# A change to a kernel

A Trainium2 kernel in raw Bass. Each change is traced through the code before it is run; then its result is given, and at the end why.

## The inputs

From the reference program:

~~~python
D_MODEL = 1024
BATCH = 1
SEQ = 256
DEPTH = 2
GRID_W = 64
CTX_LEN = 256
N_MIXERS = 2
N_POOL_LAYERS = (DEPTH + 1) // 2
N_DELTA_LAYERS = DEPTH // 2
NORM_EPS = 1e-6
POOL_WINDOWS = (2, 4, 8, 16)
N_POOL_GROUPS = 4
POOL_GROUP = D_MODEL // N_POOL_GROUPS
DN_HEADS = 8
DN_HEAD_DIM = D_MODEL // DN_HEADS
DN_CONV = 5
DN_CHUNK = 64
PEER_HEADS = 8
PEER_KEY_DIM = 256
PEER_N_KEYS = 128
PEER_N_EXPERTS = PEER_N_KEYS ** 2
PEER_TOPK = 16
PEER_BLOCK = 128
kernel_name = "hybrid_pool_deltanet_peer_dit"
_drawn_inputs = setup_inputs
def setup_inputs(seed: int = 0) -> dict:
    key = jax.random.key(seed)
    ks = jax.random.split(key, 24)
    D = D_MODEL
    f32 = jnp.float32
    nrm = lambda k, shape, s: jax.random.normal(k, shape, f32) * s
    dt = jnp.exp(jax.random.uniform(ks[13], (N_DELTA_LAYERS, 2, DN_HEADS), f32,
                                    minval=float(np.log(1e-3)), maxval=float(np.log(1e-1))))
    return {
        "x": nrm(ks[0], (BATCH, SEQ, D), 1.0),
        "c": nrm(ks[1], (BATCH, D), 1.0),
        "ctx": nrm(ks[2], (BATCH, CTX_LEN, D), 1.0),
        "c_ctx": nrm(ks[3], (D,), 1.0),
        "mod_w": nrm(ks[4], (DEPTH, D, 6 * D), 0.5 * D ** -0.5),
        "mod_b": nrm(ks[5], (DEPTH, 6 * D), 0.02),
        "norm1_g": 1.0 + nrm(ks[6], (DEPTH, D), 0.02),
        "norm2_g": 1.0 + nrm(ks[7], (DEPTH, D), 0.02),
        "pool_w": nrm(ks[8], (N_POOL_LAYERS, N_POOL_GROUPS, POOL_GROUP, POOL_GROUP), POOL_GROUP ** -0.5),
        "pool_scale": 1.0 + nrm(ks[9], (N_POOL_LAYERS, D), 0.1),
        "dn_w_in": nrm(ks[10], (N_DELTA_LAYERS, D, 4 * D + 4 * DN_HEADS), D ** -0.5),
        "dn_conv_w": nrm(ks[11], (N_DELTA_LAYERS, DN_CONV, 3 * D), DN_CONV ** -0.5),
        "dn_a_log": jnp.log(jax.random.uniform(ks[12], (N_DELTA_LAYERS, 2, DN_HEADS), f32, minval=1.0, maxval=16.0)),
        "dn_dt_bias": dt + jnp.log(-jnp.expm1(-dt)),
        "dn_norm_g": 1.0 + nrm(ks[14], (N_DELTA_LAYERS, DN_HEAD_DIM), 0.02),
        "dn_w_out": nrm(ks[15], (N_DELTA_LAYERS, D, D), D ** -0.5),
        "peer_wq": nrm(ks[16], (DEPTH, D, PEER_HEADS * PEER_KEY_DIM), D ** -0.5),
        "peer_keys": nrm(ks[17], (DEPTH, PEER_HEADS, 2, PEER_N_KEYS, PEER_KEY_DIM // 2), (PEER_KEY_DIM // 2) ** -0.5),
        "peer_u": nrm(ks[18], (DEPTH, PEER_N_EXPERTS, D), D ** -0.5),
        "peer_v": nrm(ks[19], (DEPTH, PEER_N_EXPERTS, D), 0.5),
        "final_g": 1.0 + nrm(ks[20], (D,), 0.02),
    }
def setup_inputs(seed=0):
    import zlib
    import numpy as np
    out = dict(_drawn_inputs(seed))
    spreads = {}
    factors = {'ctx': 3.055,
     'c_ctx': 4.378,
     'norm1_g': 4.146,
     'norm2_g': 3.287,
     'dn_norm_g': 8.0,
     'final_g': 2.952}
    for name, (base, spread) in spreads.items():
        noise = np.random.default_rng([zlib.crc32(name.encode()), seed]).standard_normal(out[name].shape)
        drawn = base * np.exp(spread * noise) if base else spread * noise
        out[name] = __import__('jax').numpy.asarray(drawn.astype(out[name].dtype))
    for name, factor in factors.items():
        out[name] = (out[name] * factor).astype(out[name].dtype)
    return out
~~~

## The kernel

This version passes the check below. Parts that the changes do not touch are left out, as marked.

~~~python
from contextlib import ExitStack
import numpy as np
import concourse.bass as bass
import concourse.mybir as mybir
F32 = mybir.dt.float32
F32R = mybir.dt.float32r
BF16 = mybir.dt.bfloat16
U32 = mybir.dt.uint32
ACT = mybir.ActivationFunctionType
ALU = mybir.AluOpType
AX = mybir.AxisListType
P = 128
D = 1024
NC = D // P
T = 256
DEPTH = 2
GRID_W = 64
ROWS = T // GRID_W
EPS = 1e-6
WINDOWS = (2, 4, 8, 16)
HEADS = 8
TOPK = 16
NKEYS = 128
NT = T // P
NQ = 2 * HEADS
NE = NKEYS
NMOD = 6 * NC
MOD_RING = 8
GRP = 512
N_GRP = 6 * D // GRP
NIN = 4 * NC
OCTET, QUAD = 8, 4
N_OCT = T // OCTET
ACT_GATED = 3
RING = 4
AHEAD = 2
L0 = NQ + 2 * NE
W_IN = L0
W_OUT = L0 + NIN
L1 = L0 + NIN + NC
NBLOCKS = L1 + L0
RECTS = [(0, 1), (1, 2), (2, 4), (4, 8), (8, 16)]
RECTS = [(lo, hi, TOPK // (lo + 1)) for lo, hi in RECTS]
PAIRS = [n for lo, hi, n in RECTS for a in range(lo, hi)]
PAIRS[8:] = [1] * 8
OFF = [sum(PAIRS[:a]) for a in range(TOPK)]
NCAND = sum(PAIRS)
TAIL = 8
def build(nc, a, out):
    ctx = ExitStack()
    with ctx:
        def sb(name, shape, dt=F32):
            return ctx.enter_context(nc.sbuf_tensor(name, shape, dt))
        def sem(name):
            return ctx.enter_context(nc.semaphore(name))
        buf = sb("buf", [P, NE, T])
        h_hi = sb("h_hi", [P, NC, T], F32R)
        h_lo = sb("h_lo", [P, NC, T], F32R)
        raw_all = sb("raw", [P, RING, NC, P])
        raw = [raw_all[:, i] for i in range(RING)]
        hi = [sb(f"hi{i}", [P, NC, P], F32R) for i in range(RING)]
        lo = [sb(f"lo{i}", [P, NC, P], F32R) for i in range(RING)]
        mods = sb("mods", [P, DEPTH, NMOD, 2])
        ident = sb("ident", [P, P])
        iota = sb("iota", [P, P])
        eps = sb("eps", [P, 1])
        pmark = sb("pmark", [P, 1])
        table = sb("table", [P, 16])
        gated1 = sb("gated1", [P, 16, P])
        iota_b = sb("iota_b", [P, P], BF16)
        one = sb("one", [P, 1])
        eps_q = sb("eps_q", [P, 1])
        fin_g2 = sb("fin_g2", [P, NC])
# ... lines 74 to 77 left out
        def region(block, shape, dt=F32):
            n = int(np.prod(shape))
            if dt == BF16:
                n //= 2
            v = flat[:, block * T:block * T + n]
            if dt != F32:
                v = v.bitcast(dt)
            names = "abc"[:len(shape)]
            if len(shape) > 1:
                v = v.rearrange(f"p ({' '.join(names)}) -> p {' '.join(names)}",
                                **{c: s for c, s in zip(names[1:], shape[1:])})
            return v
        def at(off, *shape):
            v = flat[:, off:off + int(np.prod(shape))]
            if len(shape) > 1:
                names = "abc"[:len(shape)]
                v = v.rearrange(f"p ({' '.join(names)}) -> p {' '.join(names)}",
                                **{c: s for c, s in zip(names[1:], shape[1:])})
            return v
# ... lines 97 to 123 left out
        WT1, X, BE, E, ET, K_t, KG0, V_t, WT0, U0 = work
        o_acc = region(40, (HEADS, T))
        WT = [WT0, WT1]
        U_t = [U0, at(19456, HEADS, P)]
        KG = [KG0, gated1[:, 0:HEADS, :]]
        QG = [at(13312, HEADS, P), gated1[:, HEADS:, :]]
        AE = [[at(12288 + 512 * q, 4, P) for q in range(2)],
              [g4[q][:, :, :].rearrange("p b t -> p (b t)").rearrange("p (a b) -> p a b", a=4) for q in range(2)]]
        BODIES = [(i // 4, (i // 2) % 2 if i % 2 == 0 else 1 - (i // 2) % 2, i % 2) for i in range(8)]
        M_CUM, M_CHUNK, M_SEG, M_STRICT, M_INCL, M_LEV = 0, 2, 3, 5, 7, 9
# ... lines 134 to 137 left out
        qT = region(96, (NQ, T))
        sc = region(112, (2 * HEADS, 2, NKEYS))
        pY = ctx.enter_context(nc.psum_tensor("pY", [P, 4, 512], F32))
        pS_pair = ctx.enter_context(nc.psum_tensor("pS", [P, 2, 512], F32))
        pG_pair = ctx.enter_context(nc.psum_tensor("pG", [P, 2, 512], F32))
        pS = [pS_pair[:, i] for i in range(2)]
# ... lines 144 to 148 left out
        lo_ready = sem("lo_ready")
        block_done = sem("block_done")
        evacuated = sem("evacuated")
# ... lines 152 to 177 left out
        picksT = sem("picksT")
        e_masked = sem("e_masked")
        e_first = sem("e_first")
        parts_ready = sem("parts_ready")
        first_ready = sem("first_ready")
        rows_gated = sem("rows_gated")
        onehot = sem("onehot")
        gates_mm = sem("gates_mm")
        gated = sem("gated")
        w_hi = sem("w_hi")
        w_lo = sem("w_lo")
        res_in = sem("res_in")
        h_in = sem("h_in")
        out_done = sem("out_done")
        fin_ready = sem("fin_ready")
        def halves(v, *shape):
            names = "abcd"[:len(shape)]
            return v.bitcast(BF16).rearrange(f"p ({' '.join(names)}) -> p {' '.join(names)}", **dict(zip(names[1:], shape[1:])))
        raw_flat = raw_all[:, :, :, :].rearrange("p r c e -> p (r c e)")
        hots = [halves(gated1[:, :, :].rearrange("p a b -> p (a b)"), 4, OCTET, P),
                halves(raw_flat[:, 2 * D:4 * D], 4, OCTET, P)]
        first_rows = halves(raw_flat[:, 0:D], 2, OCTET, P)
        pairs = halves(raw_flat[:, D:2 * D], 4, T, 2)
        i1p, i2p = pairs[:, 0], pairs[:, 1]
        g_pairs = [pairs[:, 2], pairs[:, 3], halves(gT[:, :], T, 2)]
        bank_pair = [pG_pair, pS_pair]
        def mod_slot(j):
            if j < RING:
                return raw[j][:, :, :].rearrange("p c e -> p (c e)").rearrange("p (c e) -> p c e", c=2)
            return region(44 + 4 * j, (2, GRP))
        picks = [g4[i // 2][:, :, :].rearrange("p b t -> p (b t)")[:, (i % 2) * T:(i % 2 + 1) * T] for i in range(3)]
        g_left = g4[1][:, :, :].rearrange("p b t -> p (b t)")[:, T:2 * T]
        U_ROUTE = RING * 2 * HEADS
        NEG = -3.0e38
# ... lines 212 to 241 left out
        e0 = sem("e0")
# ... lines 243 to 259 left out
        KD = 2 * L0
        NKV = 2 * HEADS
# ... lines 262 to 264 left out
        class Chain:
            def __init__(self, eng, s):
                self.eng, self.s, self.n, self.base = eng, s, 0, None
            def loop(self, i, per):
                self.base, self.i, self.per, self.start = self.n, i, per, self.n
            def end(self, trips):
                assert self.n - self.base == self.per, (self.n - self.base, self.per)
                self.n, self.base = self.base + self.per * trips, None
            def link(self, ins):
                self.mark(ins)
                self.wait()
            def mark(self, ins):
                self.n += 1
                ins.then_inc(self.s, 1)
            def wait(self):
                self.eng.wait_ge(self.s, self.n if self.base is None else self.i * self.per + self.n)
        @block.sync
        def _(sp):
            for dst, src in ((small[:, 0:2 * NC], a["cT"]), (ident[:, :], a["ident"]),
                             (small[:, 16:16 + DEPTH * NMOD], a["mod_bT"]),
                             (small[:, 112:112 + 2 * DEPTH * NC], a["gainT"]),
                             (small[:, 144:144 + NC], a["pool_scaleT"])):
                sp.dma_start(dst, src).then_inc(consts_in, 16)
            def adaln_weights(n0, n1):
                with sp.Fori(0, n1 - n0) as n:
                    for j in range(MOD_RING):
                        sp.wait_ge(mod_done, MOD_RING * n + (MOD_RING * n0 + j + 1))
                        sp.dma_start(mod_slot(j), a["mod_wT"][bass.ds(MOD_RING * n + (MOD_RING * n0 + j), 1)]
                                     .rearrange("o p c e -> p (o c) e")).then_inc(mod_in[j], 16)
            adaln_weights(0, 3)
            for dst, src in ((res[0], a["xT"]), (res[1], a["ctxT"]), (counts, a["counts"]), (pool_w, a["pool_wT"])):
                sp.dma_start(dst, src).then_inc(tokens_in, 16)
            adaln_weights(3, DEPTH * N_GRP * RING // MOD_RING)
            def stream(k0, d0, n_blocks):
                with sp.Fori(0, n_blocks // RING) as n:
                    for j in range(RING):
                        sp.wait_ge(lo_ready, RING * n + (k0 + j + 1))
                        sp.dma_start(raw[j][:, :, :], a["blocks"][bass.ds(RING * n + (d0 + j), 1)]
                                     .rearrange("o p c e -> p (o c) e")).then_inc(raw_in[j], 16)
            def stream_peer(g, k0, d0):
                stream(k0, d0, NQ + NE)
                for j in range(RING):
                    if j == AHEAD:
                        sp.wait_ge(gates_mm, N_OCT * (g + 1))
                    sp.wait_ge(lo_ready, k0 + NQ + NE + j + 1)
                    sp.dma_start(raw[j][:, :, :], a["blocks"][d0 + NQ + NE + j]).then_inc(raw_in[j], 16)
                stream(k0 + NQ + NE + RING, d0 + NQ + NE + RING, NE - RING)
            sp.wait_ge(mod_done, MOD_RING + DEPTH * RING * N_GRP)
# ... lines 313 to 319 left out
        def _(act):
            s = nc.scalar
            tables = [0]
            def preload(func):
                s.activation(table[:, tables[0]:tables[0] + 1], eps[:, :], func)
                tables[0] += 1
# ... lines 326 to 328 left out
            def norm(k, x, wait):
                wait()
                s.activation(sq, x, ACT.Square).then_inc(squares, 1)
                act.wait_ge(mean_sq, k + 1)
                if k:
                    act.wait_ge(normed, k)
                s.activation(std, pG[0][:, 0:T], ACT.Sqrt, bias=eps[:, :]).then_inc(std_ready, 1)
            def split_hi(n, k0, j):
                k = RING * n + (k0 + j) if n is not None else k0 + j
                slot = (k0 + j) % RING
                rounds = (k0 + j) // RING + 1
                act.wait_ge(raw_in[slot], (n + rounds) * 16 if n is not None else 16 * rounds)
                act.wait_ge(block_done, k + 1)
                s.copy(hi[slot][:, :, :], raw[slot][:, :, :]).then_inc(hi_ready, 1)
            def h_high(n_normed):
                act.wait_ge(normed, n_normed)
                s.copy(h_hi[:, :, :], nrm).then_inc(h_hi_ready, 1)
            def peer(g, k0, e0, last):
                preload(ACT.Gelu)
                with act.Fori(0, NQ // RING) as n:
                    for j in range(RING):
                        split_hi(n, k0, j + AHEAD)
                        act.wait_ge(block_done, RING * n + (k0 + j + 1 + RING))
                        s.copy(qT[:, bass.ds(RING * n + j, 1), :], pS[j % 2][:, 0:T].unsqueeze(1)).then_inc(evacuated, 1)
                def u_blocks(b0, nb):
                    with act.Fori(0, nb // RING) as n:
                        for j in range(RING):
                            split_hi(n, k0 + NQ + b0, j + AHEAD)
                            act.wait_ge(block_done, RING * n + (k0 + NQ + b0 + j + 1 + RING))
                            s.activation(buf[:, bass.ds(RING * n + (b0 + j), 1), :], pS[j % 2][:, 0:T].unsqueeze(1), ACT.Gelu).then_inc(evacuated, 1)
                act.wait_ge(spilled, (48, 64, 80)[g])
                u_blocks(0, U_ROUTE)
                act.wait_ge(exp_in, g + 1)
                s.activation(top[0], top[0], ACT.Exp).then_inc(exp_done, 1)
                preload(ACT.Gelu)
                u_blocks(U_ROUTE, NE - U_ROUTE)
                def gate_rows(n, o):
                    act.wait_ge(first_ready, 2 * n + (N_OCT * g + o + 1) if n is not None else N_OCT * g + o + 1)
                    for t in range(OCTET - ACT_GATED, OCTET):
                        tok = 16 * n + (8 * o + t) if n is not None else 8 * o + t
                        for q in range(3):
                            i = s.activation(hots[o % 2][:, 1 + q, t, :], first_rows[:, o % 2, t, :], ACT.Copy, scale=picks[q][:, bass.ds(tok, 1)])
                    i.then_inc(rows_gated, 1)
                act.wait_ge(parts_ready, g + 1)
                with act.Fori(0, N_OCT // 2) as n:
                    for o in range(2):
                        gate_rows(n, o)
                kv = k0 + NQ + NE
                act.wait_ge(gated, N_OCT * (g + 1))
                def v_body(n, b0, peel):
                    for j in range(RING):
                        b = RING * n + (b0 + j) if n is not None else b0 + j
                        act.wait_ge(block_done, b + (kv + 1))
                        s.copy(w_h(j), buf[:, bass.ds(b, 1), :] if n is not None else buf[:, b:b + 1, :]).then_inc(w_hi, 1)
                        if not (peel and j + AHEAD >= RING):
                            split_hi(n, kv + b0, j + AHEAD)
                nl = NE // RING - (1 if last else 0)
                with act.Fori(0, nl) as n:
                    v_body(n, 0, False)
                if last:
                    v_body(None, NE - RING, True)
            def w_h(j):
                return h_hi[:, j:j + 1, :]
            def init():
                for j in range(AHEAD):
                    split_hi(None, 0, j)
            def adaln(L, g0, groups):
                with act.Fori(0, groups // 2) as n:
                    for i in range(2):
                        m = 2 * n + (L * N_GRP + g0 + i)
                        act.wait_ge(mod_done, m * RING + RING + MOD_RING)
                        s.copy(row[i], pS[i][0:2, :]).then_inc(row_ready, 1)
            adaln(0, 0, N_GRP)
            act.wait_ge(tokens_in, 16 * 4)
# ... lines 403 to 409 left out
            act.wait_ge(h_in, 16)
            s.copy(h_hi[:, :, :], hn).then_inc(h_hi_ready, 1)
            peer(1, L0, NQ + NE, False)
            def s_evac(k0, e0, nb, f):
                with act.Fori(0, nb // RING) as n:
                    for j in range(RING):
                        split_hi(n, k0, j + AHEAD)
                        act.wait_ge(block_done, RING * n + (k0 + j + 1 + RING))
                        f(n, j)
            def to_pads(c0):
                def f(n, j):
                    act.wait_ge(conv_done, RING * n + (c0 + j + 1))
                    s.copy(pads[j][:, 2:2 + T], pS[j % 2][:, 0:T]).then_inc(evacuated, 1)
                return f
            def to_z(n, j):
                s.activation(zs[:, bass.ds(RING * n + j, 1), :], pS[j % 2][:, 0:T].unsqueeze(1), ACT.Silu).then_inc(evacuated, 1)
            norm(4, res[1], lambda: act.wait_ge(c_in, 16))
            h_high(5)
# ... lines 428 to 453 left out
            def prepare(i, ph, tile, d):
# ... lines 455 to 458 left out
                s.copy(K_t, pyf[:, 0:HEADS, :])
                s.copy(V_t, pyf[:, HEADS:, :]).then_inc(kv_sb, 1)
                act.wait_ge(be1, i + 1)
                for h in range(HEADS):
# ... lines 463 to 501 left out
        def _(ve):
# ... lines 503 to 525 left out
            def norm(k, x, layer, sub, which):
                ve.wait_ge(std_ready, k + 1)
                link(v.reciprocal(inv_std, std))
                link(v.tensor_tensor(hn, x, inv_std.unsqueeze(1).to_broadcast([P, NC, T]), ALU.mult))
                for c in range(NC):
                    ins = v.tensor_scalar(nrm[:, c, :], hn[:, c, :], mods[:, layer, (3 * sub + 1) * NC + c, which:which + 1],
                                          mods[:, layer, 3 * sub * NC + c, which:which + 1], ALU.mult, ALU.add)
                ins.then_inc(normed, 1)
            def box_add(dst, x, y):
                link(v.tensor_tensor(dst, x, y, ALU.add))
            def pool_grid():
                for g, w in enumerate(WINDOWS):
                    x = nrm[:, 2 * g:2 * g + 2, :]
                    xr = x.rearrange("p c (r w) -> p c r w", r=ROWS)
                    A, B = (t_[:, :, :].rearrange("p c n -> p (c n)")[:, 0:2 * ROWS * 96]
# ... lines 541 to 595 left out
            def finish_pool(which, g, x):
                o = pooled[:, 2 * g:2 * g + 2, :]
                link(v.tensor_tensor(o, o, counts[:, which * NC + 2 * g:which * NC + 2 * g + 2, :], ALU.mult))
                link(v.tensor_tensor(o, o, x, ALU.subtract))
            def pool_line():
                for g, w in enumerate(WINDOWS):
                    x = nrm[:, 2 * g:2 * g + 2, :]
                    A, B = (t_[:, :, 0:T + 32] for t_ in box_big)
                    link(v.memset(box_big[0][:, :, :], 0.0))
                    link(v.memset(box_big[1][:, :, :], 0.0))
                    link(v.tensor_copy(A[:, :, 16:16 + T], x))
                    line_windows(A, B, w, T, pooled[:, 2 * g:2 * g + 2, :])
                    finish_pool(1, g, x)
            box_big = box
            def add_branch(k, x, ps_of, layer, sec, which, signal):
                for c in range(NC):
                    i = v.scalar_tensor_tensor(x[:, c, :], ps_of(c), mods[:, layer, sec * NC + c, which:which + 1],
                                               x[:, c, :], ALU.mult, ALU.add)
                i.then_inc(signal, 1)
            def y_chunk(c):
                return pY[:, c // 2, (c % 2) * T:(c % 2) * T + T]
            for k in range(2):
# ... lines 618 to 625 left out
                if k == 0:
                    ve.wait_ge(spilled, 32)
            def split_lo(n, k0, j):
                k = RING * n + (k0 + j) if n is not None else k0 + j
                slot = (k0 + j) % RING
                ve.wait_ge(hi_ready, k + 1)
                v.tensor_tensor(lo[slot][:, :, :], raw[slot][:, :, :], hi[slot][:, :, :].bitcast(F32), ALU.subtract).then_inc(lo_ready, 1)
            def link_max(ins):
                link(ins)
                v.memset(mark[:, 0:1], 0.0)
            def route_unit(u, n, part):
                both = u[:, 0:256]
                without = u[:, 256:512]
                val = u[:, 512:544]
                cand = u[:, 544:600]
                candb = u[:, 608:664]
                best = u[:, 672:688]
                idx = u[:, 704:752].bitcast(U32)
                half = lambda x, hf: x[:, hf * NKEYS:(hf + 1) * NKEYS]
                a = [[val[:, 16 * hf + 8 * r:16 * hf + 8 * r + 8] for r in range(2)] for hf in range(2)]
                a0, a1 = best[:, 0:8], best[:, 8:16]
                if part == 0:
                    link_max(v.tensor_copy(both, sc.rearrange("p u h k -> p u (h k)")[:, bass.ds(n, 1), :].rearrange("p o k -> p (o k)")))
                    v.max(a[0][0], half(both, 0))
                    link_max(v.max(a[1][0], half(both, 1)))
                elif part == 1:
                    for hf in range(2):
                        v.max_index(idx[:, 16 * hf:16 * hf + 8], a[hf][0], half(both, hf))
                        i = v.match_replace(half(without, hf), a[hf][0], half(both, hf), NEG)
                    link_max(i)
                    v.max(a[0][1], half(without, 0))
                    link_max(v.max(a[1][1], half(without, 1)))
                elif part == 2:
                    for hf in range(2):
                        v.max_index(idx[:, 16 * hf + 8:16 * hf + 16], a[hf][1], half(without, hf))
                    for lo_, hi_, nb in RECTS:
                        o = cand[:, OFF[lo_]:OFF[lo_] + (hi_ - lo_) * nb].rearrange("p (a b) -> p a b", b=nb)
                        i = v.tensor_tensor(o, val[:, lo_:hi_].unsqueeze(2).to_broadcast([P, hi_ - lo_, nb]),
                                            val[:, 16:16 + nb].unsqueeze(1).to_broadcast([P, hi_ - lo_, nb]), ALU.add)
                    link_max(i)
                    link_max(v.max(a0, cand[:, 0:NCAND]))
                else:
                    v.max_index(idx[:, 32:40], a0, cand[:, 0:NCAND])
                    link_max(v.match_replace(candb[:, 0:NCAND], a0, cand[:, 0:NCAND], NEG))
                    link_max(v.max(a1, candb[:, 0:NCAND]))
                    link(v.max_index(idx[:, 40:48], a1, candb[:, 0:NCAND]))
                    v.tensor_copy(top[0][:, bass.ds(n, 1), :], best.unsqueeze(1))
                    link(v.tensor_copy(top_idx[:, bass.ds(n, 1), :], idx.unsqueeze(1)))
            UNIT_LINKS = 2 + 2 + 2 + 4
            def peer(g, k0, e0, last):
                kq, ku = k0, k0 + NQ
                with ve.Fori(0, NQ // RING) as n:
                    for j in range(RING):
                        split_lo(n, kq, j + AHEAD)
                if g == 1:
                    ve.wait_ge(spilled, 64)
                for r in range(NT):
                    ve.wait_ge(scores_done, NT * g + r + 1)
                    i = v.tensor_copy(sc[:, 8 * r:8 * r + 8].rearrange("p u h k -> p (u h k)"),
                                      pY[:, :, :].rearrange("p a b -> p (a b)"))
                    i.then_inc(scores_read, 1)
                ve.wait_ge(scores_read, NT * g + NT)
                with ve.Fori(0, 2 * HEADS) as n:
                    ch.loop(n, UNIT_LINKS)
                    for j in range(RING):
                        split_lo(n, ku, j + AHEAD)
                        route_unit(rt, n, j)
                    ch.end(2 * HEADS)
                b = RING * 2 * HEADS
                steps = post_steps()
                for i, st in enumerate(steps):
                    st(g)
                    split_lo(None, ku + b, i + AHEAD)
                b += len(steps)
                while b % RING:
                    split_lo(None, ku + b, AHEAD)
                    b += 1
                assert b <= 88, b
                with ve.Fori(0, (NE - b) // RING) as n:
                    for j in range(RING):
                        split_lo(n, ku + b, j + AHEAD)
                ve.wait_ge(picksT, g + 1)
                ve.wait_ge(lo_ready, RING + k0 + NQ + NE + AHEAD)
                twice = lambda x: x.unsqueeze(2).to_broadcast([P, T, 2])
                v.tensor_copy(g_pairs[0], twice(pG[1][:, 0:T]))
                link(v.tensor_copy(i1p, twice(pG[0][:, 0:T])))
                v.tensor_tensor(g_left, pG[1][:, 0:T], g_pairs[0][:, :, 0], ALU.subtract)
                link(v.tensor_copy(i2p, twice(pG[0][:, T:2 * T])))
                v.tensor_copy(g_pairs[1], twice(g_left))
                link(v.tensor_copy(picks[0], g_pairs[0][:, :, 0]))
                link(v.tensor_tensor(picks[2], g_left, g_pairs[1][:, :, 0], ALU.subtract))
                v.tensor_copy(g_pairs[2], twice(picks[2]))
                link(v.tensor_copy(picks[1], g_pairs[1][:, :, 0]))
                v.memset(mark[:, 4:5], 0.0).then_inc(parts_ready, 1)
                def spread(x, m):
                    return x.rearrange("p t (a b) -> p t a b", b=2)[:, 0:m]
                def per_token(x, tok, m):
                    return x[:, bass.ds(tok, m), :].unsqueeze(2).to_broadcast([P, m, P // 2, 2])
                def onehot_rows(n, o):
                    tok = 16 * n + 8 * o if n is not None else 8 * o
                    one, two = first_rows[:, o % 2], hots[o % 2]
                    cols = iota_b[:, :].rearrange("p (a b) -> p a b", b=2).unsqueeze(1).to_broadcast([P, OCTET, P // 2, 2])
                    v.tensor_tensor(spread(one, OCTET), cols, per_token(i1p, tok, OCTET), ALU.is_equal).then_inc(first_ready, 1)
                    v.tensor_tensor(spread(two[:, 0], OCTET), cols, per_token(i2p, tok, OCTET), ALU.is_equal)
                    ve.wait_ge(first_ready, 2 * n + (N_OCT * g + o + 1) if n is not None else N_OCT * g + o + 1)
                    m = OCTET - ACT_GATED
                    for q in range(3):
                        i = v.tensor_tensor(spread(two[:, 1 + q], m), spread(one, m), per_token(g_pairs[q], tok, m), ALU.mult)
                    i.then_inc(onehot, 1)
                def apply_gates(n, o):
                    ve.wait_ge(gates_mm, 2 * n + (N_OCT * g + o + 1) if n is not None else N_OCT * g + o + 1)
                    x = buf[:, :, bass.ds(16 * n + 8 * o, OCTET)] if n is not None else buf[:, :, 8 * o:8 * o + OCTET]
                    v.tensor_tensor(x, x, bank_pair[o % 2][:, :, :].rearrange("p q (t b) -> p b (q t)", b=P), ALU.mult).then_inc(gated, 1)
# ... lines 739 to 746 left out
                kv = k0 + NQ + NE
                def v_body(n, b0, peel):
                    for j in range(RING):
                        b = RING * n + (b0 + j) if n is not None else b0 + j
                        ve.wait_ge(w_hi, b + (NE * g + 1))
                        v.tensor_tensor(h_lo[:, j:j + 1, :], buf[:, bass.ds(b, 1), :] if n is not None else buf[:, b:b + 1, :],
                                        h_hi[:, j:j + 1, :].bitcast(F32), ALU.subtract).then_inc(w_lo, 1)
                        if not (peel and j + AHEAD >= RING):
                            split_lo(n, kv + b0, j + AHEAD)
# ... lines 756 to 760 left out
            def post_steps():
                A_ = rt[:, 0:256]
                B_ = rt[:, 256:512]
                A3, B3, step3 = (rt[:, o:o + 256].rearrange("p (u k) -> p u k", k=TOPK) for o in (0, 256, 544))
                g16 = rt[:, 512:528]
                g16r = rt[:, 528:544]
                pos = top[1]
                val = top[0]
                hot = region(96, (HEADS, TOPK, TOPK))
                hotm = region(104, (HEADS, TOPK, TOPK))
                def softmax_in(g):
                    link(v.tensor_copy(g16, val[:, :, 0]))
                    v.tensor_tensor(val, val, g16.unsqueeze(2).to_broadcast([P, 16, TOPK]), ALU.subtract).then_inc(exp_in, 1)
                    link(v.tensor_scalar(A3, pos, -(OFF[TAIL] - 1.0), 0.0, ALU.add, ALU.max))
                    link(v.tensor_tensor(B3, pos, A3, ALU.subtract))
                def off_a(m):
                    def f(g):
                        if m < TAIL:
                            link(v.scalar_tensor_tensor(A3, pos, float(OFF[m]), A3, ALU.is_ge, ALU.add))
                        w = float(PAIRS[m - 1] - (m == TAIL))
                        link(v.tensor_scalar(step3, pos, float(OFF[m]), w, ALU.is_ge, ALU.mult))
                        link(v.tensor_tensor(B3, B3, step3, ALU.subtract))
                    return f
                def gather(which, tile, part):
                    pick = (A_ if which == 0 else B_)[:, tile * P:(tile + 1) * P]
                    lst = top[2 + which][:, tile * HEADS:(tile + 1) * HEADS, :]
                    dst = (gi1 if which == 0 else gi2)[:, tile * P:(tile + 1) * P]
                    io = iota[:, 0:TOPK]
                    def f(g):
                        if part == 0:
                            link(v.tensor_tensor(hot.rearrange("p h k a -> p (h k) a"), pick.unsqueeze(2).to_broadcast([P, P, TOPK]),
                                                 io.unsqueeze(1).to_broadcast([P, P, TOPK]), ALU.is_equal))
                        elif part == 1:
                            link(v.tensor_tensor(hotm, hot, lst.unsqueeze(2).to_broadcast([P, HEADS, TOPK, TOPK]), ALU.mult))
                        else:
                            link(v.tensor_reduce(dst.rearrange("p (h k) -> p h k", h=HEADS), hotm, AX.X, ALU.add))
                    return f
                gi1, gi2 = region(112, (256,)), region(113, (256,))
                def softmax_out(g):
                    ve.wait_ge(exp_done, g + 1)
                    link(v.tensor_reduce(g16, val, AX.X, ALU.add))
                    link(v.reciprocal(g16r, g16))
                    link(v.tensor_tensor(val, val, g16r.unsqueeze(2).to_broadcast([P, 16, TOPK]), ALU.mult))
                def done(g):
                    v.tensor_copy(picks[0], gi1)
                    v.tensor_copy(picks[1], gi2)
                    v.tensor_copy(picks[2], val.rearrange("p u k -> p (u k)")).then_inc(picks_ready, 1)
                return ([softmax_in] + [off_a(m) for m in range(1, TAIL + 1)] +
                        [gather(which, tile, part) for which in range(2) for tile in range(NT) for part in range(3)] +
                        [softmax_out, done])
            def h_low(k, src):
                ve.wait_ge(h_hi_ready, k + 1)
                v.tensor_tensor(h_lo[:, :, :], src, h_hi[:, :, :].bitcast(F32), ALU.subtract).then_inc(h_split, 1)
# ... lines 814 to 872 left out
            def mask(i):
                return masks[:, i:i + 1, :].to_broadcast([P, HEADS, P])
            def mask4(i):
                return masks[:, i:i + 1, :].to_broadcast([P, 4, P])
# ... lines 877 to 975 left out
        def _(pool):
# ... lines 977 to 986 left out
            def peer(g):
                pool.wait_ge(h_split, (1, 2, 6)[g])
                pool.dma_start(keys, a["keysT"][g // 2]).then_inc(keys_in, 16)
# ... lines 990 to 997 left out
            peer(1)
            pool.wait_ge(block_done, RING + KD)
            pool.dma_start(res[0], a["x_res"]).then_inc(res_in, 16)
            pool.dma_start(res[1], a["c_res"]).then_inc(c_in, 16)
            for dst, src in ((masks, a["masks"]), (cw, a["conv_wT"]), (w_ab, a["w_abT"]), (ab_c[:, 0:2], a["ab_rows"]),
                             (ab_c[:, 2], a["a_log"]), (out_g, a["out_gT"]), (fin_g2[:, :], a["final_gT"])):
                pool.dma_start(dst, src).then_inc(consts2_in, 16)
            pool.wait_ge(lo_ready, KD + AHEAD + RING)
            with pool.Fori(0, (NKV + NIN) // RING) as n:
                for j in range(RING):
                    slot = (j + AHEAD) % RING
                    pool.wait_ge(hi_ready, RING * n + (KD + j + AHEAD + 1))
                    g_.tensor_tensor(lo[slot][:, :, :], raw[slot][:, :, :], hi[slot][:, :, :].bitcast(F32), ALU.subtract).then_inc(lo_ready, 1)
            for i, (ph, tile, d) in enumerate(BODIES):
                pool.wait_ge(kv_sb, i + 1)
# ... lines 1013 to 1017 left out
                pool.wait_ge(e_masked, i + 1)
                g_.tensor_tensor(E, E, ident[:, :].unsqueeze(1).to_broadcast([P, HEADS, P]), ALU.add).then_inc(e_first, 1)
                if ph:
                    pool.wait_ge(er, i - 3)
# ... lines 1022 to 1027 left out
            peer(2)
            pool.wait_ge(block_done, RING + K2 + L0)
            pool.dma_start(res[0], a["x_res"]).then_inc(res_in, 16)
            pool.wait_ge(normed, 8)
# ... lines 1032 to 1034 left out
        def _(pe):
# ... lines 1036 to 1038 left out
            cs = small[:, 160:160 + 2 * NC].rearrange("p (c b) -> p c b", b=2)
            t_.matmul(pS[0][:, 0:2], ones_mean, inv_d[:, :].to_broadcast([P, 2]), start=True, stop=True).then_inc(mod_done, MOD_RING)
            def adaln(L, g0, groups):
                def products(n, i):
                    for j in range(RING):
                        slot = RING * (i % 2) + j
                        pe.wait_ge(mod_in[slot], n * 16 + (L * N_GRP + g0 + i + 2) // 2 * 16)
                        for c in range(2):
                            mm = t_.matmul(pS[i % 2][0:2, :], cs[:, 2 * j + c, :], mod_slot(slot)[:, c, :],
                                           start=(j == 0 and c == 0), stop=(j == RING - 1 and c == 1))
                        mm.then_inc(mod_done, 1)
                def to_channels(n, i):
                    pe.wait_ge(row_ready, 2 * n + (L * N_GRP + g0 + i + 1))
                    for q in range(GRP // P):
                        col = 16 * n + (8 * (g0 + i) + 2 * q)
                        t_.matmul(pG[L][:, bass.ds(col, 2)], row[i][:, q * P:(q + 1) * P], ident[0:2, 0:2],
                                  start=True, stop=True, skip_group_check=True).then_inc(mods_T, 1)
                products(0, 0)
                with pe.Fori(0, groups // 2 - 1) as n:
# ... lines 1058 to 1064 left out
            adaln(0, 0, N_GRP)
            t_.matmul(pS[0][:, 0:2], ones_mean, inv_d[:, :].to_broadcast([P, 2]), start=True, stop=True).then_inc(block_done, RING)
            t_.matmul(pS[0][:, 0:2], ones_mean, inv_d[:, :].to_broadcast([P, 2]), start=True, stop=True).then_inc(evacuated, 2)
            def norm(k):
                pe.wait_ge(squares, k + 1)
                if k == 0:
                    pe.wait_ge(mod_ready, 1)
                for c in range(NC):
                    mm = t_.matmul(pG[0][:, 0:T], ones_mean, sq[:, c, :], start=(c == 0), stop=(c == NC - 1))
                mm.then_inc(mean_sq, 1)
            def pool_project(k):
                pe.wait_ge(pooled_ready, k + 1)
                for g in range(4):
                    for o in range(2):
                        for i in range(2):
                            mm = t_.matmul(pY[:, g, o * T:(o + 1) * T], pool_w[:, 4 * g + 2 * i + o, :], pooled[:, 2 * g + i, :],
                                           start=(i == 0), stop=(i == 1), skip_group_check=True)
                mm.then_inc(pool_mm, 1)
            def s_block(n, k0, e0, j, w=T):
                slot = (k0 + j) % RING
                out = pS[j % 2][:, 0:w]
                pe.wait_ge(lo_ready, RING * n + (k0 + j + 1 + RING))
                pe.wait_ge(evacuated, RING * n + (e0 + j + 1))
                for c in range(NC):
                    t_.matmul(out, hi[slot][:, c, :], h_hi[:, c, :], start=(c == 0), stop=False)
                    t_.matmul(out, hi[slot][:, c, :], h_lo[:, c, :], start=False, stop=False)
                    mm = t_.matmul(out, lo[slot][:, c, :], h_hi[:, c, :], start=False, stop=(c == NC - 1))
                mm.then_inc(block_done, 1)
                return mm
            def s_blocks(k, e, nb):
                with pe.Fori(0, nb // RING) as n:
                    for j in range(RING):
                        s_block(n, k, e, j)
            def peer(g, k0, e0, last):
                pe.wait_ge(h_split, (1, 2, 6)[g])
                s_blocks(k0, e0, NQ)
                pe.wait_ge(evacuated, 2 + e0 + NQ)
                pe.wait_ge(keys_in, 16 * (g + 1))
                if g == 1:
                    pe.wait_ge(fin_ready, 1)
                for r in range(NT):
                    if r:
                        pe.wait_ge(scores_read, NT * g + r)
                    for q in range(NQ):
                        mm = t_.matmul(pY[:, q // 4, (q % 4) * P:(q % 4 + 1) * P], qT[:, q, r * P:(r + 1) * P], keys[:, q, :],
                                       start=True, stop=True, skip_group_check=True)
                    mm.then_inc(scores_done, 1)
                s_blocks(k0 + NQ, e0 + NQ, NE)
                pe.wait_ge(picks_ready, g + 1)
                for q, (dst, off) in enumerate([(pG[0], 0), (pG[0], T), (pG[1], 0)]):
                    for r in range(NT):
                        mm = t_.transpose(dst[:, off + r * P:off + (r + 1) * P], picks[q][:, r * P:(r + 1) * P], ident[:, :])
                mm.then_inc(picksT, 1)
                def gate_matmuls(n, o):
                    done = 2 * n + (N_OCT * g + o + 1) if n is not None else N_OCT * g + o + 1
                    pe.wait_ge(onehot, done)
                    pe.wait_ge(rows_gated, done)
                    if n is not None:
                        pe.wait_ge(gated, 2 * n + (N_OCT * g + o - 1))
                    for t in range(OCTET):
                        for q in range(3):
                            mm = t_.matmul(bank_pair[o % 2][:, t // QUAD, (t % QUAD) * P:(t % QUAD + 1) * P], hots[o % 2][:, 0, t, :],
                                           hots[o % 2][:, 1 + q, t, :], start=(q == 0), stop=(q == 2), skip_group_check=True)
                    mm.then_inc(gates_mm, 1)
                gate_matmuls(None, 0)
                pe.wait_ge(evacuated, 2 + e0 + NQ + NE)
                gate_matmuls(None, 1)
                with pe.Fori(0, N_OCT // 2 - 1) as n:
                    for o in range(2):
                        gate_matmuls(n, o + 2)
                kv = k0 + NQ + NE
                def v_block(n, b0, j, first, lastb):
                    slot = (kv + j) % RING
                    pe.wait_ge(lo_ready, (RING * n + (kv + b0 + j + 1 + RING)) if n is not None else kv + b0 + j + 1 + RING)
                    pe.wait_ge(w_lo, (RING * n + (NE * g + b0 + j + 1)) if n is not None else NE * g + b0 + j + 1)
                    for c in range(NC):
                        o = pY[:, c // 2, (c % 2) * T:(c % 2) * T + T]
                        w1, w2 = h_hi[:, j, :], h_lo[:, j, :]
                        t_.matmul(o, hi[slot][:, c, :], w1, start=first and c % 2 == 0, stop=False, skip_group_check=True)
                        t_.matmul(o, hi[slot][:, c, :], w2, start=False, stop=False, skip_group_check=True)
                        mm = t_.matmul(o, lo[slot][:, c, :], w1, start=False, stop=lastb, skip_group_check=True)
                    mm.then_inc(block_done, 1)
                for j in range(RING):
                    v_block(None, 0, j, j == 0, False)
                with pe.Fori(0, NE // RING - 1) as n:
                    for j in range(RING):
                        v_block(n, RING, j, False, False)
# ... lines 1152 to 1158 left out
            def ab_project(k, first):
                pe.wait_ge(normed, 5 + k)
                for r in range(NT):
                    for c in range(NC):
                        mm = t_.matmul(pG[1][:, (2 * k + r) * 32:(2 * k + r + 1) * 32], nrm[:, c, r * P:(r + 1) * P], w_ab[:, c, :],
                                       start=(c == 0), stop=(c == NC - 1), skip_group_check=True)
                mm.then_inc(ab_mm, 1)
# ... lines 1166 to 1287 left out
def blocks_of(m):
    return m.reshape(NC, P, -1, P).transpose(2, 1, 0, 3)
def chan(v):
    return np.moveaxis(v.reshape(v.shape[:-1] + (NC, P)), -1, 0)
def chunk_masks():
    r, c = np.arange(P)[:, None], np.arange(P)[None, :]
    same = r // 64 == c // 64
    z = np.zeros((P, P))
    m = [same & (r <= c), same & (r >= c), same, (r < 64) | (z > 0), (r >= 64) | (z > 0)]
    m += [np.where(x, 0.0, -1e30) for x in (same & (r < c), same & (r > c), same & (r <= c), same & (r >= c))]
    for lv in range(6):
        s = 2 ** lv
        x = (r // (2 * s) == c // (2 * s)) & (r % (2 * s) >= s) & (c % (2 * s) < s)
        m += [x, x.T]
    return np.ascontiguousarray(np.stack([np.asarray(x, np.float32) for x in m], 1))
def inverse_counts():
    out = np.zeros((2 * NC, T), np.float32)
    def line(n, w):
        t = np.arange(n)
        return np.clip(t - w // 2 + w, 0, n) - np.clip(t - w // 2, 0, n)
    for g, w in enumerate(WINDOWS):
        out[2 * g:2 * g + 2] = (1.0 / (line(ROWS, w)[:, None] * line(GRID_W, w)[None, :])).reshape(-1)
        out[NC + 2 * g:NC + 2 * g + 2] = 1.0 / line(T, w)
    return np.ascontiguousarray(np.broadcast_to(out, (P, 2 * NC, T)))
def kernel(**x):
# ... lines 1313 to 1343 left out
    aps = {k: nc.dram_tensor("in_" + k, v.shape, mybir.dt.from_np(v.dtype), kind="ExternalInput").ap() for k, v in arrays.items()}
    for k in ("x_res", "x_h", "c_res"):
        aps[k] = nc.dram_tensor("spill_" + k, (P, NC, T), F32, kind="Internal").ap()
    out = nc.dram_tensor("out", (P, NC, T), F32, kind="ExternalOutput").ap()
# ... lines 1348 to 1351 left out
~~~

## The check

Each version is built for the chip and then run in the instruction-level simulator with its race detector on. The run must end, and the outputs must be finite and agree with the reference within bounds. A version can fail by a data race, a semaphore race, a deadlock, NaN or inf, wrong values, a read of memory that it has not written, or a refusal by the build. The simulator fills memory that was never written with NaN and refuses most reads of bytes that still belong to an earlier tile. The race detector takes semaphore waits and drains, with what follows from them, as order. Queue order serves between TensorE's matmuls and transposes, except in the row-tile case below; on another engine it does not order a compute instruction's write after an earlier compute instruction's read, whatever the distance. It also counts as data races, when nothing orders them, two engines on one PSUM bank and 32-partition quadrant, reads included; two matmuls from different row tiles of one tiling mode into one bank and quadrant; and two Pool instructions in which different Q7 cores both read or both write the same 16 partitions, the cores being counted from each operand's start partition. A wait on an engine's compute instruction covers its earlier compute instructions. Most reads of SBUF or PSUM bytes last written under another tensor's name are refused, padding included.

## Change 1, to the kernel above

~~~diff
--- before.py
+++ after.py
@@ -54,8 +54,8 @@
         def sem(name):
             return ctx.enter_context(nc.semaphore(name))
         buf = sb("buf", [P, NE, T])
-        h_hi = sb("h_hi", [P, NC, T], F32R)
-        h_lo = sb("h_lo", [P, NC, T], F32R)
+        h_both = sb("h_both", [P, 2, NC, T], F32R)
+        h_hi, h_lo = h_both[:, 0], h_both[:, 1]
         raw_all = sb("raw", [P, RING, NC, P])
         raw = [raw_all[:, i] for i in range(RING)]
         hi = [sb(f"hi{i}", [P, NC, P], F32R) for i in range(RING)]
@@ -190,6 +190,7 @@
         h_in = sem("h_in")
         out_done = sem("out_done")
         fin_ready = sem("fin_ready")
+        activated = sem("activated")
         def halves(v, *shape):
             names = "abcd"[:len(shape)]
             return v.bitcast(BF16).rearrange(f"p ({' '.join(names)}) -> p {' '.join(names)}", **dict(zip(names[1:], shape[1:])))
@@ -348,14 +349,13 @@
                 with act.Fori(0, NQ // RING) as n:
                     for j in range(RING):
                         split_hi(n, k0, j + AHEAD)
-                        act.wait_ge(block_done, RING * n + (k0 + j + 1 + RING))
-                        s.copy(qT[:, bass.ds(RING * n + j, 1), :], pS[j % 2][:, 0:T].unsqueeze(1)).then_inc(evacuated, 1)
                 def u_blocks(b0, nb):
                     with act.Fori(0, nb // RING) as n:
                         for j in range(RING):
                             split_hi(n, k0 + NQ + b0, j + AHEAD)
-                            act.wait_ge(block_done, RING * n + (k0 + NQ + b0 + j + 1 + RING))
-                            s.activation(buf[:, bass.ds(RING * n + (b0 + j), 1), :], pS[j % 2][:, 0:T].unsqueeze(1), ACT.Gelu).then_inc(evacuated, 1)
+                            act.wait_ge(evacuated, RING * n + (2 + e0 + NQ + b0 + j + 1))
+                            b = buf[:, bass.ds(RING * n + (b0 + j), 1), :]
+                            s.activation(b, b, ACT.Gelu).then_inc(activated, 1)
                 act.wait_ge(spilled, (48, 64, 80)[g])
                 u_blocks(0, U_ROUTE)
                 act.wait_ge(exp_in, g + 1)
@@ -674,9 +674,15 @@
             UNIT_LINKS = 2 + 2 + 2 + 4
             def peer(g, k0, e0, last):
                 kq, ku = k0, k0 + NQ
+                def add_halves(n, b0, j, dst):
+                    ve.wait_ge(block_done, RING * n + (kq + b0 + j + 1 + RING) if n is not None else kq + b0 + j + 1 + RING)
+                    v.tensor_reduce(dst, pS[(b0 + j) % 2].rearrange("p (o a t) -> p o t a", o=1, a=2), AX.X, ALU.add).then_inc(evacuated, 1)
+                def u_sum(n, b0, j):
+                    add_halves(n, NQ + b0, j, buf[:, bass.ds(RING * n + (b0 + j), 1), :] if n is not None else buf[:, b0 + j:b0 + j + 1, :])
                 with ve.Fori(0, NQ // RING) as n:
                     for j in range(RING):
                         split_lo(n, kq, j + AHEAD)
+                        add_halves(n, 0, j, qT[:, bass.ds(RING * n + j, 1), :])
                 if g == 1:
                     ve.wait_ge(spilled, 64)
                 for r in range(NT):
@@ -689,21 +695,26 @@
                     ch.loop(n, UNIT_LINKS)
                     for j in range(RING):
                         split_lo(n, ku, j + AHEAD)
+                        u_sum(n, 0, j)
                         route_unit(rt, n, j)
                     ch.end(2 * HEADS)
                 b = RING * 2 * HEADS
                 steps = post_steps()
                 for i, st in enumerate(steps):
+                    u_sum(None, b, i)
                     st(g)
                     split_lo(None, ku + b, i + AHEAD)
                 b += len(steps)
                 while b % RING:
                     split_lo(None, ku + b, AHEAD)
+                    u_sum(None, b, 0)
                     b += 1
                 assert b <= 88, b
                 with ve.Fori(0, (NE - b) // RING) as n:
                     for j in range(RING):
                         split_lo(n, ku + b, j + AHEAD)
+                        u_sum(n, b, j)
+                ve.wait_ge(activated, NE * (g + 1))
                 ve.wait_ge(picksT, g + 1)
                 ve.wait_ge(lo_ready, RING + k0 + NQ + NE + AHEAD)
                 twice = lambda x: x.unsqueeze(2).to_broadcast([P, T, 2])
@@ -1091,13 +1102,26 @@
                     mm = t_.matmul(out, lo[slot][:, c, :], h_hi[:, c, :], start=False, stop=(c == NC - 1))
                 mm.then_inc(block_done, 1)
                 return mm
+            def pair_block(n, k0, e0, j):
+                slot = (k0 + j) % RING
+                out = pS[j % 2]
+                pe.wait_ge(lo_ready, RING * n + (k0 + j + 1 + RING))
+                pe.wait_ge(evacuated, RING * n + (e0 + j + 1))
+                for c in range(NC):
+                    t_.matmul(out, hi[slot][:, c, :], h_both[:, :, c, :], start=(c == 0), stop=False, skip_group_check=True)
+                    mm = t_.matmul(out[:, 0:T], lo[slot][:, c, :], h_hi[:, c, :], start=False, stop=(c == NC - 1), skip_group_check=True)
+                mm.then_inc(block_done, 1)
+            def pair_blocks(k, e, nb):
+                with pe.Fori(0, nb // RING) as n:
+                    for j in range(RING):
+                        pair_block(n, k, e, j)
             def s_blocks(k, e, nb):
                 with pe.Fori(0, nb // RING) as n:
                     for j in range(RING):
                         s_block(n, k, e, j)
             def peer(g, k0, e0, last):
                 pe.wait_ge(h_split, (1, 2, 6)[g])
-                s_blocks(k0, e0, NQ)
+                pair_blocks(k0, e0, NQ)
                 pe.wait_ge(evacuated, 2 + e0 + NQ)
                 pe.wait_ge(keys_in, 16 * (g + 1))
                 if g == 1:
@@ -1109,7 +1133,7 @@
                         mm = t_.matmul(pY[:, q // 4, (q % 4) * P:(q % 4 + 1) * P], qT[:, q, r * P:(r + 1) * P], keys[:, q, :],
                                        start=True, stop=True, skip_group_check=True)
                     mm.then_inc(scores_done, 1)
-                s_blocks(k0 + NQ, e0 + NQ, NE)
+                pair_blocks(k0 + NQ, e0 + NQ, NE)
                 pe.wait_ge(picks_ready, g + 1)
                 for q, (dst, off) in enumerate([(pG[0], 0), (pG[0], T), (pG[1], 0)]):
                     for r in range(NT):
~~~

### Trace

1. The diff in order.
- `h_hi`, `h_lo` become views of one tensor `h_both` [P, 2, NC, T], F32R, with the same bytes in total.
- New semaphore `activated`.
- ACT `peer`: the `qT` copy and its `block_done` wait go. `u_blocks` waits `evacuated`, then runs Gelu in place on `buf` and increments `activated`.
- DVE `peer`: `add_halves`/`u_sum` read a whole pS bank, write `qT` or `buf`, and increment `evacuated`. They are placed in the query loop, the route loop, the post steps, the filler and the last U loop. A wait on `activated` follows.
- PE: `pair_block` uses a 512-column output and replaces `s_block` for the Q and U blocks.

2. `h_both`. `h_both[:, :, c, :]` is [P, 2, 256], so 512 moving columns, and `out = pS[j % 2]` is 512 fp32, one 2 KiB bank. The Trainium skill allows 128×512 moving and one bank per output. `h_hi[:, c, :]`, `h_hi[:, j:j+1, :]` and the bitcasts on slices still index a three-dimensional view. A 3-D moving pattern feeds a 2-D output of equal count, 512 against 512. The printed lines show no shape rule against it, so a small build risk stays.

3. Arithmetic of `pair_block`. At c=0 the hi product has `start=True` over all 512 columns: the left half holds hi·h_hi and the right half hi·h_lo. Next `lo·h_hi` goes to columns 0:256 with `start=False`, where the bits are set, so it adds. For c=1..7 everything adds. The left half plus the right half equals the old three-term sum. Is the right half left unstopped? The last stop names only 0:T, but the Trainium skill says `last_mm` has no observable effect, and `skip_group_check=True` is on both calls.

4. `add_halves` operands. `pS[..].rearrange("p (o a t) -> p o t a", o=1, a=2)` is [P, 1, 256, 2]. Reducing X gives [P, 1, 256], the shape of `qT[:, ds(..,1), :]` and of `buf[:, b:b+1, :]`. There is one PSUM input, an fp32 SBUF output, and VectorE may read PSUM. Bank parity: `(b0 + j) % 2` with b0 = 0, 16+0, 16+64+i, 16+87, 16+88. PE uses the block's position within fours; block 87 has j=3, bank 1, and DVE takes 103 % 2 = 1. They agree.

5. Counts, first peer (k0=0, e0=0). PE block 0 waits `lo_ready >= 5` and `evacuated >= 1`; the preset of 2 covers the latter. PE block 2 waits `evacuated >= 3`, the first `add_halves`. DVE for block 0 waits `block_done >= 5`, with a preset of RING=4, so block 0 is done. Block 15 waits 20. ACT for U block 0 waits `evacuated >= 2+16+1 = 19`, exactly DVE's 17th increment; U block 127 waits 146, the last.

6. Could the new DVE wait deadlock? Trip 0 on DVE: `split_lo` of block 2, then the sum of block 0. Block 0 needs hi 0 and lo 0, made two ahead. `split_hi` of block 4 needs block 0 done, not its sum. Block 2 needs the sum of 0, which DVE issues before splitting block 3. The chain advances. At the route boundary ACT finishes U 0..63 with hi up to 65, then waits `exp_in`. DVE runs `u_sum(64)`, whose lo was split at the end of the route loop, then `softmax_in` signals. Only then does `split_lo` of 66 wait for ACT. `softmax_out` waits `exp_done`, which ACT gave before resuming. No cycle.

7. Post steps: 1 + 8 + 12 + 2 = 23 steps, so sums 64..86. At i=22 the split is block 88. The filler splits 89, sums 87, and b becomes 88. The loop has 10 trips with sums 88..127 and splits 90..129. Each block is summed once, and the lo count is as before.

8. Does DVE write `buf` before spills finish reading it? The old writer, ACT, sat behind `act.wait_ge(spilled, (48, 64, 80)[g])`; the printed DVE `peer` waits `spilled` only for g=1. ACT's query loop splits hi up to U block 1, then waits `spilled`, and only then splits U block 2. DVE runs `split_lo(n, ku, j + AHEAD)`, which waits for hi of U block 2, before `u_sum(n, 0, 0)`. So the first `buf` sum stands behind that spill wait in all three groups. For `qT`, the old copy preceded the spill wait too, and DVE now first waits on a hi that ACT issued inside the same `peer`, hence after all of ACT's earlier waits.

9. Same-engine write after read on DVE. `done` reads `gi1` at block 112 without a link, and `u_sum(112)` overwrites it. `u_sum(88)`'s increment follows `done`; PE block 90 waits for it; `block_done` of 90 is waited for by `u_sum(90)`. A wait covers the earlier instructions, so block 112 is ordered. `hot` and `hotm` are linked, and `sc` is read under linked route units. The h_lo reads of the previous V stage pass through `w_lo` and `block_done`.

10. `evacuated` now has DVE as incrementer in `peer` and ACT in `s_evac`. Can their increments mix? After each U stage PE waits `2 + e0 + NQ + NE`, so every DVE increment precedes later projection blocks and hence ACT's increments. Entering `peer(2)`, PE first waits `h_split` 6, behind the second layer's mixer. Some of that section is left out, but its result depends on ACT's evacuated projections. The preset by PE precedes its own blocks.

11. Gelu in place: ACT reads `buf` after DVE's increment, and DVE waits `activated >= 128·(g+1)` before the gate phase. ACT makes 64+64 increments a group, so `apply_gates` reads finished values. DVE's wait comes after its last sum, which lets ACT finish. ACT's V-stage reads still wait `gated`.

12. PSUM neighbours. pS goes to gate matmuls for odd octets only after the full `evacuated` wait, now meaning that DVE has read. Even octets use pG, which the sums never touch. PE writes one pS bank while DVE reads the other, and a bank's reuse waits for the sum two back. The reduces inserted between route parts use `evacuated`, not the chain, so `UNIT_LINKS` 10 still holds.

13. Weighing. No fault follows from the printed lines. The riskiest new access is DVE's write of `buf` over spilled residuals, closed by `split_lo(n, ku, j + AHEAD)` waiting on a `hi_ready` that ACT issues after its `spilled` wait. What remains is the builder's acceptance of the 3-D moving view and the half-bank stop. The forecast is a pass.

Verdict before the run: it passes the check (chance of passing: 80 in 100).

### Result

The version passed the check.

## Why change 1 passed

A near version deadlocked:

~~~text
DeadlockException: Deadlock detected!
simulate(): machine quiescent with 14 timeline(s) still parked — deadlock:
  Core 0: DVE waits for ACT, ACT waits for DVE.
  The program has branches, so an instruction said to be still to come may never run.
  Core 0: DVE is stuck at I-3194 (TensorTensor, kernel.py:632): hi_ready (Sem104) is 82 and must be >= 83. ACT I-900 (TensorCopy, kernel.py:343) would add 1, but comes 7 instructions after I-883, where ACT is stuck; 57 more instructions would add to it.
  Core 0: ACT is stuck at I-883 (Activa
~~~

From that version to this one:

~~~diff
--- before.py
+++ after.py
@@ -702,7 +702,7 @@
                 steps = post_steps()
                 for i, st in enumerate(steps):
-                    split_lo(None, ku + b, i + AHEAD)
                     u_sum(None, b, i)
                     st(g)
+                    split_lo(None, ku + b, i + AHEAD)
                 b += len(steps)
                 while b % RING:
~~~

The change could most easily have broken where the route loop hands over to the post steps. ACT has then run `u_blocks(0, U_ROUTE)`: 64 Gelus, with `split_hi` reaching U block 65. It next stands at `act.wait_ge(exp_in, g + 1)`. Only `softmax_in`, the first step, increments `exp_in`. The lines `u_sum(None, b, i)`, `st(g)`, `split_lo(None, ku + b, i + AHEAD)`, in that order, let DVE signal before it asks for U block 66. `u_sum` of block 64 needs nothing further from ACT, because its hi and lo were split during the route loop.

The near version put `split_lo` first. In the first group, block 66 is stream index 82, so `ve.wait_ge(hi_ready, k + 1)` asks for 83. ACT had made 16 + 66 = 82, which is the message's "hi_ready (Sem104) is 82 and must be >= 83". The message is cut at ACT's instruction, "I-883 (Activa". It is likely the Exp: the Gelu of block 63 needs `evacuated` 82, and the route loop's sums had supplied that.

The deciding rule comes from the code: an in-order engine must issue the increment its partner awaits before it waits on that partner's later work. The skill page on hangs lists unsatisfiable semaphore waits as a cause.

The trace in hindsight. The forecast was right. Step 6 decided it: it put ACT at `exp_in` with hi up to 65, and placed `softmax_in` before the `split_lo` of 66, which is the order the near version lacked. The last step ranked the spilled residuals as the riskiest access instead, but step 6 had already closed the hand-over.

Step 10 rested partly on left-out mixer lines for the third group.

The pass settles, for the builder and simulator, the doubts of steps 2 and 3: the 3-D moving view `h_both[:, :, c, :]` against a 512-column output, and a stop that names only columns 0:256. No chip run is shown.

To carry over. When evacuation work moves from one in-order engine to another that also signals it, find each point where the first engine stops for a signal, and check that the second issues that signal before waiting on the first engine's next block.
